# A change to a kernel

A Trainium2 kernel in raw Bass. Each change is traced through the code before it is run; then its result is given, and at the end why.

## The inputs

From the reference program:

~~~python
D_MODEL = 1024
BATCH = 1
SEQ = 512
DEPTH = 2
GRID_W = 64
CTX_LEN = 256
Q_BLOCK = 128
ROPE_BASE = 10000.0
EPS = 1e-6
NEG_INF = -1e30
MLA_HEADS = 8
MLA_Q_RANK = 256
MLA_KV_RANK = 128
MLA_NOPE = 64
MLA_ROPE = 32
MLA_V = 64
SWA_HEADS = 8
SWA_KV_HEADS = 2
SWA_DIM = 64
SWA_WINDOW = 128
NA_HEADS = 8
NA_DIM = 64
NA_KH = 8
NA_KW = 16
GQA_HEADS = 4
GQA_KV_HEADS = 2
GQA_DIM = 128
D_FF = 2816
CONV_W = 3
EVEN_MLA_IN = MLA_Q_RANK + MLA_KV_RANK + MLA_ROPE
EVEN_SWA_IN = (SWA_HEADS + 2 * SWA_KV_HEADS) * SWA_DIM
EVEN_IN = EVEN_MLA_IN + EVEN_SWA_IN
EVEN_MIX = MLA_HEADS * MLA_V + SWA_HEADS * SWA_DIM
ODD_NA_IN = 3 * NA_HEADS * NA_DIM
ODD_GQA_IN = (GQA_HEADS + 2 * GQA_KV_HEADS) * GQA_DIM
ODD_IN = ODD_NA_IN + ODD_GQA_IN
ODD_MIX = NA_HEADS * NA_DIM + GQA_HEADS * GQA_DIM
kernel_name = 'hybrid_mla_swa_natten_gqa_convffn_prefix'
~~~

The reference program's inputs, by name, type and shape:

~~~text
x: float32 [1, 512, 1024]
c: float32 [1, 1024]
ctx: float32 [1, 256, 1024]
c_ctx: float32 [1024]
ada_w: float32 [2, 1024, 6144]
ada_b: float32 [2, 6144]
pre_mix_g: float32 [2, 1024]
post_mix_g: float32 [2, 1024]
pre_ffn_g: float32 [2, 1024]
post_ffn_g: float32 [2, 1024]
ffn_up: float32 [2, 1024, 5632]
ffn_conv_w: float32 [2, 3, 2816]
ffn_conv_b: float32 [2, 2816]
ffn_down: float32 [2, 2816, 1024]
even_w_in: float32 [1, 1024, 1184]
even_w_out: float32 [1, 1024, 1024]
mla_q_norm_g: float32 [1, 256]
mla_w_uq: float32 [1, 256, 768]
mla_kv_norm_g: float32 [1, 128]
mla_w_ukv: float32 [1, 128, 1024]
swa_sink: float32 [1, 8]
odd_w_in: float32 [1, 1024, 2560]
odd_w_out: float32 [1, 1024, 1024]
na_rpb: float32 [1, 8, 15, 31]
gqa_q_g: float32 [1, 128]
gqa_k_g: float32 [1, 128]
~~~

## The kernel

This version passes the check below. Parts that the changes do not touch are left out, as marked.

~~~python
import math
from contextlib import ExitStack
import concourse.bass as bass
import numpy as np
from concourse import mybir
P = 128
D = 1024
LAT, CTX = 512, 256
ROWS = LAT + CTX
LT, NT = LAT // P, ROWS // P
KC = D // P
GRID_W = 64
# ... lines 13 to 15 left out
MLA_IN = Q_RANK + KV_RANK + ROPE_D
# ... lines 17 to 19 left out
FT = FF // P
ADA_COLS = 256
ADA_UNITS = 6 * D // ADA_COLS
ADA_FIRST = 2 * D // ADA_COLS
ADA_USES = (ADA_UNITS - ADA_FIRST) // 2
# ... lines 25 to 28 left out
NA_ROWS = 14
# ... lines 30 to 33 left out
    def inc(self, instruction):
        instruction.then_inc(self.sem, 1)
        self.n += 1
    def wait(self):
        self.eng.wait_ge(self.sem, self.term + self.n)
def run_loop(eng, first, last, body, chain=None, growth=0):
# ... lines 40 to 56 left out
        self.scale = d ** -0.5
        self.full = tiles == NT
# ... lines 59 to 62 left out
        halves, lat = ((0, 1, 2), (3, 4, 5)), ((0, 1), (2, 3))
# ... lines 64 to 67 left out
        self.first = int(name == "mla")
# ... lines 69 to 81 left out
    def unit(self, t):
        if self.name in ("mla", "gqa"):
            return (t, (0, 3), (3, 3)) if t < LT else (t, (4, 1), (5, 1))
        if self.name == "na":
            return t, (0, LT), (LT, NT - LT)
        if t >= LT:
            return t, (LT, 0), (LT, NT - LT)
        lo = max(t - 1, 0)
        return t, (lo, min(t + 2, LT) - lo), (LT, NT - LT)
# ... lines 91 to 97 left out
def build(nc, I, C, out):
# ... lines 99 to 110 left out
    with ctx:
# ... lines 112 to 115 left out
        G_EL, Y_EL = FT * ROWS, NT * D
# ... lines 117 to 119 left out
        act_hi, act_lo = sb("act_hi", [P, KC, ROWS], f32r), sb("act_lo", [P, KC, ROWS], f32r)
        w_raw = sb("w_raw", [P, 2, 2048])
        w_hi, w_lo = sb("w_hi", [P, 2, 2048], f32r), sb("w_lo", [P, 2, 2048], f32r)
# ... lines 123 to 140 left out
        ssy, ssx = sb("ssy", [P, 2, NT]), sb("ssx", [P, NT])
        rsy, rsx = sb("rsy", [P, NT]), sb("rsx", [P, NT])
# ... lines 143 to 146 left out
        Y = arena[:, G_EL:G_EL + Y_EL].rearrange("p (t d) -> p t d", t=NT)
# ... lines 148 to 152 left out
        mod_row = [[kilo(2 * m + v) for v in range(2)] for m in range(3)]
        x_in = [kilo(6), kilo(7)]
        x_new = [kilo(8), kilo(9)]
        h_tok = [kilo(10), kilo(11), kilo(14)]
# ... lines 157 to 163 left out
        def split(name, shape):
            n = math.prod(shape[1:])
            t = nc.alloc_sbuf_tensor_at(name, shape, f32r, offset=at[0])
            at[0] += 4 * n
            return t
# ... lines 169 to 208 left out
        def bank(b, n=512, off=0):
            return ps[:, b * 512 + off:b * 512 + off + n]
        c_in, const_in = sem("c_in"), sem("const_in")
        passed = sem("passed")
        sc_ready, ada_summed = sem("sc_ready"), sem("ada_summed")
        w_in = [sem("w_in0"), sem("w_in1")]
        w_in_late = [sem("w_in_late0"), sem("w_in_late1")]
        w_hi_done, w_lo_done = sem("w_hi_done"), sem("w_lo_done")
        ada_in = [sem("ada_in0"), sem("ada_in1")]
        ada_out = [sem("ada_out0"), sem("ada_out1")]
        mm_done = sem("mm_done")
        acc_evac = sem("acc_evac")
        t_done, t_hi, t_free = sem("t_done"), sem("t_hi"), sem("t_free")
# ... lines 222 to 224 left out
        mod_in, gain_in = sem("mod_in"), sem("gain_in")
        x_ld = [sem("x_ld0"), sem("x_ld1")]
        x_st = [sem("x_st0"), sem("x_st1")]
        sum_y, rs_y, x_added = sem("sum_y"), sem("rs_y"), sem("x_added")
        sum_x, rs_x, h_scaled, h_ready = sem("sum_x"), sem("rs_x"), sem("h_scaled"), sem("h_ready")
# ... lines 230 to 244 left out
        g_hi, g_lo = sem("g_hi"), sem("g_lo")
# ... lines 246 to 258 left out
        IN_CHUNKS = [[(0, MLA_IN, range(NT)), (MLA_IN, 512, range(NT)), (MLA_IN + 512, 256, range(NT))],
                     [(0, 512, range(LT)), (512, 512, range(NT)), (1024, 512, range(NT)),
                      (1536, 512, range(LT)), (2048, 512, range(NT))]]
        ROWT = [NT, LT]
# ... lines 263 to 336 left out
        def base(name, what):
            return BASE[name][what]
        PV0 = OL0 = 1
        ADA_IN0 = list(range(TURN0)) + list(range(TURN0 + NT, 22))
        def ada_round(layer, g):
            if layer == 0:
                return base("in0", "t") + ADA_IN0[g - ADA_FIRST]
            return base("up0", "t") + g
        def at_least(eng, sem, value):
            if not (isinstance(value, int) and value <= 0):
                eng.wait_ge(sem, value)
# ... lines 348 to 350 left out
        def wait_apart(eng, *waits):
            for s, v in waits:
                eng.wait_ge(s, v)
                eng.sem_inc(passed, 1)
        NORMS = {
            "norm0": (None, (0, 1), (0, 0), None, ("pre_mix_g", 0), None, None),
            "norm1": ((0, 2), (0, 4), (0, 3), ("post_mix_g", 0), ("pre_ffn_g", 0), None, 0),
            "norm2": ((0, 5), (1, 1), (1, 0), ("post_ffn_g", 0), ("pre_mix_g", 1), 0, 1),
            "norm3": ((1, 2), (1, 4), (1, 3), ("post_mix_g", 1), ("pre_ffn_g", 1), 1, 2),
            "norm4": ((1, 5), None, None, ("post_ffn_g", 1), None, 2, "out"),
        }
        NORM_TILES = {"norm0": NT, "norm1": N0, "norm2": NT, "norm3": N1, "norm4": N1}
        LATE = 4
        SPLIT_PLACE = {20: 17, 21: 18, 17: 19, 18: 20, 19: 21}
        def late_order(T):
            first = [(t, n) for t in range(2) for n in (20, 21, 18)] + [(t, 19) for t in range(2)]
            middle = [(t, n) for t in range(2, T - 2) for n in (18, 20, 21, 19)]
            return first + middle + [(t, n) for pair in ((18, 20), (21, 19)) for t in (T - 2, T - 1) for n in pair]
        def ends(order, t):
# ... lines 370 to 374 left out
        def out_order(T):
            first, last = ([(t, n) for n in range(2) for t in ts] for ts in ((0, 1), (T - 2, T - 1)))
            return first + [(t, n) for t in range(2, T - 2) for n in range(2)] + last
        def last_mm(name, t):
            T = NORM_TILES[name]
            order = late_order(T) if "down" in AFTER[name] else out_order(T)
            return base(name, "mm") - len(order) + ends(order, t)
        def first_slot_free(name):
            T = NORM_TILES[name]
            order = late_order(T) if "down" in AFTER[name] else out_order(T)
# ... lines 385 to 392 stand in the diff
            if k is None:
                return I["x"][0, t * P:(t + 1) * P, :] if t < LT else I["ctx"][0, (t - LT) * P:(t - LT + 1) * P, :]
# ... lines 395 to 398 left out
        def _(sp):
# ... lines 400 to 421 left out
            def ada_unit(layer, g, slot):
                v = I["ada_w"][layer].rearrange("(k p) c -> p k c", p=P)
                sp.dma_start(ada_raw[:, slot], v[:, :, ds(g * ADA_COLS, ADA_COLS)]).then_inc(ada_in[slot], 16)
                b = I["ada_b"][layer:layer + 1, ds(g * ADA_COLS, ADA_COLS)]
                sp.dma_start(late_bias[0:33:32, slot], b.to_broadcast([2, ADA_COLS])).then_inc(ada_in[slot], 16)
# ... lines 427 to 434 left out
            def mod_loads(name):
                gate, scale, shift = NORMS[name][:3]
# ... lines 437 to 439 left out
                for m, lc in enumerate((gate, scale, shift)):
                    if lc is None:
                        continue
                    for v in range(NORM_STREAMS[name]):
                        src = mods[lc[0], v:v + 1, lc[1] * D:(lc[1] + 1) * D]
                        sp.dma_start(mod_row[m][v], src.to_broadcast([P, D])).then_inc(mod_in, 16)
            def gain_loads(name):
                post, pre = NORMS[name][3:5]
# ... lines 448 to 454 stand in the diff
                    if t < 2 and NORMS[name][5] is not None:
                        for s in range(2):
                            sp.wait_ge(x_st[s], 16 * base(name, "xs") // 2)
                    if t >= 2 and NORMS[name][0] is None:
                        sp.wait_ge(h_scaled, base(name, "h") + t - 1)
                    elif t >= 2:
                        sp.wait_ge(x_added, base(name, "y") + t - 1)
                        q = t - 2
                        dst = out[0, q * P:(q + 1) * P, :] if st == "out" else xs[st][q * P:(q + 1) * P, :]
                        sp.dma_start(dst, x_new[q % 2]).then_inc(x_st[q % 2], 16)
                    if t < T:
                        sp.dma_start(x_in[t % 2], x_source(name, t)).then_inc(x_ld[t % 2], 16)
            def head_loads(name, a, before):
                def rows(src, c, n, tiles=NT):
                    return src[0:tiles * P, c:c + n].rearrange("(t p) c -> p t c", p=P)
                def load_v(p, s):
# ... lines 471 to 476 left out
                    if a.name == "swa":
                        dst, src = v[:, :, 0:64], rows(proj[0], p // 2 * 64 + MLA_IN + 640, 64)
                    elif a.name == "na":
                        dst, src = v, rows(proj[1], p * P + 1024, P)
# ... lines 481 to 571 left out
            for layer in range(2):
# ... lines 573 to 593 left out
                up, w_up, w_down = f"up{layer}", base(f"up{layer}", "w"), base(f"down{layer}", "w")
# ... lines 595 to 598 left out
                if layer == 0:
                    sp.wait_ge(x_added, base(nm, "y") + NT)
                    for g in range(2):
                        ada_unit(1, g, g)
                def up_trip(i):
# ... lines 604 to 614 stand in the diff
                        for k in range(2):
                            wait_apart(sp, (w_lo_done, i * 2 + (w0 + k - 1)))
                            down_unit(layer, i * 4 + 2 * k, half, (w0 + k) % 2)
                    if half:
                        sp.wait_ge(w_lo_done, w0 - 1)
                        for n in (20, 21):
# ... lines 621 to 633 stand in the diff
                        down_unit(layer, 2 * (19 - FT // 2), half, 1)
                    else:
                        sp.wait_ge(w_lo_done, w0 + FT // 2 - 1 - 1)
# ... lines 637 to 651 stand in the diff
                x_moves(nf, range(NORM_TILES[nf], NORM_TILES[nf] + 2))
                if layer == 0:
# ... lines 654 to 656 left out
        def _(pe):
# ... lines 658 to 690 left out
            def ada_across(r, slot, count):
                ring_free(r)
                pe.wait_ge(ada_summed, count)
                for v, half, row, cols in ADA_QUARTERS:
                    last = mm(bank(6 + slot, ADA_COLS)[row:row + 1, cols], ones[:, 0:1], ada_sum[:, v, cols],
                              start=True, stop=True)
                last.then_inc(t_done, 1)
            def turn(r, rb, srcs, pn=P):
# ... lines 699 to 705 left out
            def weights(u):
                pe.wait_ge(w_lo_done, u + 1)
            def norm_turn(name, t):
                pe.wait_ge(h_ready, base(name, "h") + t + 1)
                src = h_tok[t % (2 if name == "norm0" else 3)]
                for half in range(2):
                    r = base(name, "t") + 2 * t + half
                    turn(r, r, [src[:, (4 * half + k) * P:(4 * half + k + 1) * P] for k in range(4)])
            def first_norm_turns():
                for t in range(NT):
                    norm_turn("norm0", t)
                    if t:
                        pe.wait_ge(t_free, base("norm0", "t") + 2 * t)
                        first_tile(0, t - 1)
                pe.wait_ge(t_free, base("norm0", "t") + 2 * NT)
                first_tile(0, NT - 1)
            def turned(name, t):
# ... lines 723 to 735 stand in the diff
            def unit_mm(slot, tiles, kn, n, lhs, k0, start, stop, wk0=0, after=None, before=None):
                wh = w_hi[:, slot, :]
                wl = w_lo[:, slot, :]
                for b, t in enumerate(tiles):
                    if len(tiles) == 1:
# ... lines 741 to 753 left out
            def first_tile(layer, b):
                name = f"in{layer}"
                u = base(name, "w")
                _, cn, tiles = IN_CHUNKS[layer][0]
# ... lines 758 to 921 left out
            def out_projection(layer):
                name, nm = f"out{layer}", ("norm1", "norm3")[layer]
                u, ev = base(name, "w"), base(name, "ev")
                T = ROWT[layer]
                tiles = range(T)
                pe.wait_ge(o_lo, OL0 + base(name, "hd"))
                for n in range(2):
                    weights(u)
                    unit_mm(u % 2, tiles, 4, 512, (act_hi, act_lo), 4 * n, n == 0, n == 1)
# ... lines 931 to 952 stand in the diff
                            pe.wait_ge(acc_evac, base(name, "ev") - T + b + 1)
                        for k in range(KC):
                            cols = slice(half * 1024 + k * P, half * 1024 + (k + 1) * P)
                            last = three_moving(o, w_hi[:, j, cols], w_lo[:, j, cols],
                                                *(m[:, k, g * 256:(g + 1) * 256] for m in (act_hi, act_lo)),
                                                k == 0, k == KC - 1)
                        if g == T // 2 - 1:
                            last.then_inc(mm_done, 1)
# ... lines 961 to 977 left out
                def last_product(slot):
# ... lines 979 to 992 left out
                    for half in range(2):
                        passes(half, range(KC // 2, KC), bank(b + 2 * half), slice(0, LAT)).then_inc(mm_done, 1)
                def tile(i, k, free, ends=False):
                    pe.wait_ge(w_lo_done, i * 2 + (U0 + k + 1))
                    if free:
                        pe.wait_ge(gated, i * 2 + (F0 + k - 1))
                    if ends:
                        last_product(k)
# ... lines 1001 to 1020 stand in the diff
                name = f"down{layer}"
                U0, G0, ev = base(name, "w"), base(name, "g"), base(name, "ev")
                tiles = range(ROWT[layer])
                nf = ("norm2", "norm4")[layer]
                H = FT // 2
# ... lines 1026 to 1028 left out
                def late(t, n, stop):
                    pe.wait_ge(w_lo_done, U0 + split_place(n) + 1)
                    pe.wait_ge(g_lo, G0 + split_place(n) + 1)
                    s, at, k0 = late_home(n)
                    unit_mm(s, [t], 2, 512, (act_hi, act_lo), k0, False, stop, wk0=at // 512)
                for half in range(2):
                    def unit(i, k, start=False, stop=False):
                        n = half * H + 1 + k
                        place = split_place(i * 2 + n) if isinstance(i, int) else i * 2 + n
                        pe.wait_ge(w_lo_done, place + (U0 + 1))
                        pe.wait_ge(g_lo, place + (G0 + 1))
                        s = n % 2
                        unit_mm(s, tiles, 2, 512, (act_hi, act_lo), 2 * s, start, stop,
# ... lines 1042 to 1061 stand in the diff
                        if layer == 0:
                            ada_across(ada_round(1, FT + 1), 1, FT + 2)
                    for b in tiles:
                        last_use[b] = ev + b + 1
                    ev += len(tiles)
            pe.wait_ge(sc_ready, 1)
            mm(bank(0, 2)[0:2, :], silu[:, 0, 0:2], silu[:, 0, 0:2], start=True, stop=True).then_inc(pv_done, 1)
# ... lines 1069 to 1090 left out
        def _(act):
            A = nc.scalar.activation
            own = Chain(act, act_self)
            for dst, src in CVEC:
                act.dma_start(dst, src, allow_slow_non_contiguous=True).then_inc(c_in, 16)
            act.wait_ge(c_in, 16)
            A(cexp[:, :, :], cvec[:, :, :], ACT.Exp, scale=-1.0).then_inc(act_self, 1)
            own.n += 1
            for dst, src in FIRST:
                act.dma_start(dst, src, allow_slow_non_contiguous=True).then_inc(ident_in, 16)
            def split_hi(u, s, n, per=None):
                A(w_hi[:, s, 0:n], w_raw[:, s, 0:n], ACT.Copy).then_inc(w_hi_done, 1)
            def w_loaded(u):
# ... lines 1104 to 1110 stand in the diff
                    if n >= 2:
# ... lines 1112 to 1141 stand in the diff
            def in_projection(layer, sizes):
                W0 = base(f"in{layer}", "w")
# ... lines 1144 to 1150 stand in the diff
                def evict(c):
                    spec = IN_SPECS[layer][c]
                    n = spec["n"]
                    for x, t in enumerate(in_tiles(layer, c)):
                        ev, st, _, nsq = in_counts(layer, c, x)
                        act.wait_ge(mm_done, in_done(layer, c, x))
# ... lines 1157 to 1295 left out
                def step(i, k, half, c, w=1024, g=True):
                    n = c + k
                    done = (mm_done, i * (2 * T) + (M0 + (n + 1) * T))
                    if w:
                        wait_apart(act, done, (w_in[n % 2], i * 32 + 32 * ((U0 + n + 2) // 2 + 1) - loads_less(U0)))
                        split_hi(None, n % 2, w)
                    else:
                        wait_apart(act, done)
                    if g:
                        m = n + 2 - (H if n + 2 >= H and half is None else 0)
                        g_split(i * 4 + 2 * ((n + 2) % H if half is None else n + 2 - half * H), n % 2)
# ... lines 1307 to 1351 left out
        def _(dve):
# ... lines 1353 to 1371 left out
            def late_evac(r, slot, use):
                dve.wait_ge(t_done, r + 1)
                at_least(dve, ada_out[slot], (use - 1) * 16)
                for v, half, row, cols in ADA_QUARTERS:
                    to = slice(32 * v, 32 * v + 1)
                    last = V.tensor_add(late_row[to, slot, cols], bank(6 + slot, ADA_COLS)[row:row + 1, cols],
                                        late_bias[to, slot, cols])
                last.then_inc(t_free, 1)
            def modulation(name):
                gate, scale = NORMS[name][:2]
                y, h = gate is not None, scale is not None
                streams = range(NORM_STREAMS[name])
# ... lines 1384 to 1395 stand in the diff
                    for v in range(2):
                        w, x = ada_raw[:, slot, k, :], silu[:, k, v:v + 1]
# ... lines 1398 to 1404 left out
                        if k == KC - 1 and v == 1:
                            ins.then_inc(ada_summed, 1)
                        else:
                            own.inc(ins)
            def first_norm():
                T, T0, H0 = NT, base("norm0", "t"), base("norm0", "h")
# ... lines 1411 to 1422 left out
            def scale_h(name, q, x, h):
                V.scalar_tensor_tensor(out=h, in0=x, scalar=rsx[:, q:q + 1], in1=mod_row[1][q // LT],
                                       op0=ALU.mult, op1=ALU.mult).then_inc(h_scaled, 1)
            def shift_h(name, q, h):
                dve.wait_ge(h_scaled, base(name, "h") + q + 1)
                V.tensor_add(h, h, mod_row[2][q // LT]).then_inc(h_ready, 1)
            def split_h(name, q):
                for half in range(2):
                    r = base(name, "t") + 2 * q + half
                    dve.wait_ge(t_hi, base(name, "th") + 2 * q + half + 1)
                    cols = (slice(None), slice(4 * half, 4 * half + 4), slice(q * P, (q + 1) * P))
                    minus_hi(act_lo[cols], bank(6 + r % 2).rearrange("p (k r) -> p k r", k=4), act_hi[cols], t_free)
            def gate_first_half(name):
                T, E0 = NORM_TILES[name], base(name, "ev") - 2 * NORM_TILES[name]
                own.wait()
                for t in range(T):
                    dve.wait_ge(acc_evac, E0 + t + 1)
                    own.inc(V.tensor_mul(Y[:, t, 0:512], Y[:, t, 0:512], mod_row[0][t // LT][:, 0:512]))
            def norm(name, late=None):
# ... lines 1442 to 1470 stand in the diff
                dst = mla_in[t] if layer == 0 and c == 0 else stage[st % STAGES][:, 0:spec["n"]]
                dve.wait_ge(acc_evac, ev + 1)
                rotary = spec["rope"] is not None and t < LT
# ... lines 1474 to 1505 left out
                def split(n):
                    split_lo(W0 + n + 2, n % 2, sizes[n])
# ... lines 1508 to 1620 left out
            def feed_up(layer):
                name = f"up{layer}"
                M0, U0, F0, T0 = (base(name, k) for k in ("mm", "w", "f", "t"))
                full = layer == 0
# ... lines 1625 to 1627 left out
                def tile(i, k, size, ada=int(full)):
# ... lines 1629 to 1636 left out
                    for a, b in segments:
                        last = V.scalar_tensor_tensor(out=c[:, a:b - 1], in0=g[:, a + 1:b], scalar=prm[:, 0, 2:3],
# ... lines 1639 to 1641 left out
                    dve.wait_ge(mm_done, i * 4 + (M0 + 2 * k + 2))
                    dst = G[:, ds(i * 2 + k, 1), :].rearrange("p o r -> p (o r)")
                    if full:
                        V.tensor_mul(dst[:, LAT:ROWS], c[:, LAT:ROWS], bank(3 * k + 1, CTX, CTX))
# ... lines 1646 to 1658 stand in the diff
                        for n in range(2):
# ... lines 1660 to 1668 stand in the diff
                U0, G0 = base(name, "w"), base(name, "g")
                H = FT // 2
# ... lines 1671 to 1675 left out
                def step(i, k, c, half, w=1024, g=True):
                    n = c + k
                    if w:
                        split_lo(i * 2 + (U0 + n + 2), n % 2, w)
# ... lines 1680 to 1699 stand in the diff
                    place = split_place(n)
# ... lines 1701 to 1707 stand in the diff
            own.inc(V.memset(ones[:, :], 1.0))
            V.memset(mhalf[:, :], -0.5).then_inc(o_lo, 1)
# ... lines 1710 to 1715 left out
            V.tensor_mul(silu[:, :, 0:2], cvec[:, :, :], cexp[:, :, :]).then_inc(sc_ready, 1)
# ... lines 1717 to 1757 left out
        def _(pool):
            Q = nc.gpsimd
            own = Chain(pool, pool_self)
            def ada_store(layer, r, slot, g):
                pool.wait_ge(t_free, r + 1)
                src = late_row[0:33:32, slot, :] if layer else ada_row[:, slot, :]
                pool.dma_start(mods[layer, :, ds(g * ADA_COLS, ADA_COLS)], src)\
                    .then_inc(ada_out[slot], 16)
# ... lines 1766 to 1841 left out
            def attention(name, a):
# ... lines 1843 to 1851 left out
                for k, (p, u) in enumerate(a.steps):
                    n = len(keys_of(a.units[u]))
                    for x in range(2):
                        pool.wait_ge(rc_done, S0 + 2 * k + x + 1)
                        v = (sunk if a.name == "swa" else biased)[k % 2][x][:, ROWS - n * P:ROWS]
                        Q.tensor_scalar(v, v, rinv[:, k % 2, x:x + 1], 1.0, ALU.mult, ALU.mult).then_inc(p_scaled, 1)
# ... lines 1858 to 1864 left out
            norm("norm1")
# ... lines 1866 to 1872 stand in the diff
            pool.dma_start(rpb[:, 48:48 + 31], I["na_rpb"][0].rearrange("h r c -> (h r) c")).then_inc(tz_in, 16)
            pool.wait_ge(tz_in, 16)
            own.inc(Q.tensor_scalar(rpb[:, :], rpb[:, :], 1.0 / NA.scale, 1.0, ALU.mult, ALU.mult))
# ... lines 1876 to 1883 stand in the diff
            attention("gqa", GQA)
            norm("norm3")
            norm("norm4")
            for s in range(2):
                pool.wait_ge(x_st[s], 16 * total["xs"] // 2)
                pool.wait_ge(ada_out[s], 16 * (ADA_USES + ADA_UNITS // 2))
# ... lines 1890 to 1918 left out
    arrays, I, C = {}, {}, {}
# ... lines 1920 to 1933 left out
~~~

## The check

Each version is built for the chip and then run in the instruction-level simulator with its race detector on. The run must end, and the outputs must be finite and agree with the reference within bounds. A version can fail by a data race, a semaphore race, a deadlock, NaN or inf, wrong values, a read of memory that it has not written, or a refusal by the build. The simulator fills memory that was never written with NaN and refuses most reads of bytes that still belong to an earlier tile. The race detector takes semaphore waits and drains, with what follows from them, as order. Queue order serves between TensorE's matmuls and transposes, except in the row-tile case below; on another engine it does not order a compute instruction's write after an earlier compute instruction's read, whatever the distance. It also counts as data races, when nothing orders them, two engines on one PSUM bank and 32-partition quadrant, reads included; two matmuls from different row tiles of one tiling mode into one bank and quadrant; and two Pool instructions in which different Q7 cores both read or both write the same 16 partitions, the cores being counted from each operand's start partition. A wait on an engine's compute instruction covers its earlier compute instructions. Most reads of SBUF or PSUM bytes last written under another tensor's name are refused, padding included.

## Change 1, to the kernel above

~~~diff
--- before.py
+++ after.py
@@ -385,8 +385,13 @@
             return base(name, "mm") - len(order) + max(i for i, (_, n) in enumerate(order) if n % 2 == 0) + 1
         def loads_less(u):
             return 32 * (u >= base("in1", "w"))
-        IN1_START = [("turn", 3), (0, 0), (0, 1), (0, 2), (1, 0), ("turn", 4), (1, 1), (1, 2), ("turn", 5), (0, 3), (1, 3)]
+        TURNS_OUT = {NT: (6, 7, 9), LT: (5, 6)}
+        TURNS_DOWN = (12, 15, 19)
         AFTER = {"norm1": "out0", "norm2": "down0", "norm3": "out1", "norm4": "down1"}
+        def gain_home(name, n):
+            if name in ("norm2", "norm4"):
+                return Y[:, 2 * n:2 * n + 2, 512:1024]
+            return h_tok[n].rearrange("p (a c) -> p a c", a=2)
         NORM_STREAMS = {"norm0": 2, "norm1": 2, "norm2": 2, "norm3": 1, "norm4": 1}
         def x_source(name, t):
             k = NORMS[name][5]
@@ -448,7 +453,8 @@
                 for n, g in enumerate((post, pre)):
                     if g is not None:
                         src = I[g[0]][g[1]:g[1] + 1, :]
-                        sp.dma_start(h_tok[n], src.to_broadcast([P, D])).then_inc(gain_in, 16)
+                        src = src.to_broadcast([P, D]).rearrange("p (a c) -> p a c", a=2)
+                        sp.dma_start(gain_home(name, n), src).then_inc(gain_in, 16)
             def x_moves(name, tiles):
                 T, st = NORM_TILES[name], NORMS[name][6]
                 for t in tiles:
@@ -604,11 +610,12 @@
                     for k in range(2):
                         wait_apart(sp, (w_lo_done, i * 2 + (w_up + 2 + k - 1)))
                         up_unit(layer, i * 2 + (k + 2), k)
-                        if layer == 0 and not (isinstance(i, int) and i == k == 0):
-                            wait_apart(sp, (t_free, i * 2 + (base(up, "t") + k)))
-                            ada_unit(1, i * 2 + (k + 1), 1 - k)
+                        if layer == 0 and not (isinstance(i, int) and i * 2 + k < 3):
+                            wait_apart(sp, (t_free, i * 2 + (base(up, "t") + k - 2)))
+                            ada_unit(1, i * 2 + (k - 1), 1 - k)
                 up_trip(0)
-                run_loop(sp, 1, FT // 2 - 1, up_trip)
+                up_trip(1)
+                run_loop(sp, 2, FT // 2 - 1, up_trip)
                 for half in range(2):
                     w0 = w_down + half * (FT // 2)
                     def down_trip(i):
@@ -621,13 +628,16 @@
                             down_unit(layer, 2 * (n - FT // 2), half, n % 2, 1024)
                     down_trip(0)
                     if layer == half == 0:
-                        sp.wait_ge(t_free, ada_round(1, FT - 3) + 1)
-                        ada_unit(1, FT - 1, 1)
-                        for k in range(2):
-                            run_loop(sp, 1 + 2 * k, 3 + 2 * k, down_trip)
-                            sp.wait_ge(t_free, ada_round(1, FT - 2 + k) + 1)
-                            ada_unit(1, FT + k, k)
+                        for i in range(5):
+                            if i:
+                                down_trip(i)
+                            sp.wait_ge(t_free, ada_round(1, FT - 5 + i) + 1)
+                            ada_unit(1, FT - 3 + i, (FT - 3 + i) % 2)
                     else:
+                        if half:
+                            if layer == 0:
+                                sp.wait_ge(ada_summed, ADA_UNITS)
+                            gain_loads(nf)
                         run_loop(sp, 1, FT // 4 - half, down_trip)
                     if half:
                         sp.wait_ge(w_lo_done, w_down + split_place(17) + 1)
@@ -637,15 +647,14 @@
                         down_unit(layer, 4 * (FT // 4), half, (w0 + FT // 2 - 1) % 2)
                 sp.wait_ge(g_lo, base(f"down{layer}", "g") + 16)
                 mod_loads(nf)
+                sp.wait_ge(g_lo, base(f"down{layer}", "g") + 17)
+                x_moves(nf, range(2))
                 if layer == 0:
                     w_in1 = base("in1", "w")
                     units = [(I["odd_w_in"][0], 4 * n, 4, c, cn) for c, cn, _ in IN_CHUNKS[1] for n in range(2)]
                     units += [(I["odd_w_out"][0], 4 * n, 4, c, 512) for c in (0, 512) for n in range(2)]
                     for n in range(2):
                         k_unit(w_in1 + n, *units[n])
-                sp.wait_ge(g_lo, base(f"down{layer}", "g") + FT)
-                gain_loads(nf)
-                x_moves(nf, range(2))
                 x_moves(nf, range(2, NORM_TILES[nf]))
                 if layer == 0:
                     k_unit(w_in1 + 2, *units[2])
@@ -723,13 +732,18 @@
                 pe.wait_ge(t_free, base(name, "t") + 2 * (t + 1))
             def into_projection():
                 u = base("in1", "w")
-                for what, t in IN1_START:
-                    if what == "turn":
-                        norm_turn("norm2", t)
-                        continue
-                    weights(u + what)
+                def part(n, t):
+                    weights(u + n)
                     turned("norm2", t)
-                    unit_mm((u + what) % 2, [t], 4, 512, (act_hi, act_lo), 4 * what, what == 0, what == 1)
+                    unit_mm((u + n) % 2, [t], 4, 512, (act_hi, act_lo), 4 * n, n == 0, n == 1)
+                norm_turn("norm2", 3)
+                for t in range(LT):
+                    part(0, t)
+                norm_turn("norm2", 4)
+                part(1, 0)
+                norm_turn("norm2", 5)
+                for t in range(1, LT):
+                    part(1, t)
             last_use = [0] * 6
             def bank_free(b):
                 at_least(pe, acc_evac, last_use[b])
@@ -931,22 +945,22 @@
                     u += 1
                 for b in tiles:
                     last_use[b] = ev + b + 1
-                for t, n in out_order(T):
+                for i, (t, n) in enumerate(out_order(T)):
                     weights(u + n)
                     unit_mm((u + n) % 2, [t], 4, 512, (act_hi, act_lo), 4 * n, n == 0, n == 1)
-                    if n and t >= 3:
-                        norm_turn(nm, t - 3)
+                    if i in TURNS_OUT[T]:
+                        norm_turn(nm, TURNS_OUT[T].index(i))
                 for b in tiles:
                     last_use[b] = ev + T + b + 1
             def feed_up(layer):
                 name = f"up{layer}"
                 F0, U0, full = base(name, "f"), base(name, "w"), layer == 0
                 nm, T = ("norm1", "norm3")[layer], ROWT[layer]
-                def rows_product(j, g):
+                def rows_product(j, g, halves=(0, 1)):
                     weights(U0 + j)
                     for t in (2 * g, 2 * g + 1):
                         turned(nm, t)
-                    for half in range(2):
+                    for half in halves:
                         b = 3 * j + 2 * half if g < 2 else 3 * j + 1
                         o = bank(b, 256, 256 * g) if g < 2 else bank(b, CTX, CTX * half)
                         if b < T:
@@ -1001,20 +1015,25 @@
                     else:
                         product(0, k)
                         product(1, k)
-                    if full and not ends:
-                        ada_across(i * 2 + (base(name, "t") + k - 1), 1 - k, i * 2 + k)
-                todo = [(j, g) for g in range(T // 2) for j in range(2)]
-                for t in range(T - 3, T):
-                    if T == NT:
-                        rows_product(*todo.pop(0))
-                    norm_turn(nm, t)
-                    if T == LT and t > T - 3:
-                        rows_product(*todo.pop(0))
-                for j, g in todo:
-                    rows_product(j, g)
+                    if full and not (isinstance(i, int) and i * 2 + k < 3):
+                        ada_across(i * 2 + (base(name, "t") + k - 3), 1 - k, i * 2 + (k - 2))
                 if full:
-                    ada_across(base(name, "t"), 0, 1)
-                run_loop(pe, 1, FT // 2 - 1, lambda i: [tile(i, k, True) for k in range(2)])
+                    norm_turn(nm, 3)
+                    rows_product(0, 0)
+                    rows_product(0, 1)
+                else:
+                    rows_product(0, 0)
+                norm_turn(nm, T - 2)
+                rows_product(1, 0, (0,))
+                norm_turn(nm, T - 1)
+                rows_product(1, 0, (1,))
+                rows_product(0, T // 2 - 1)
+                if full:
+                    rows_product(1, 1)
+                rows_product(1, T // 2 - 1)
+                for k in range(2):
+                    tile(1, k, True)
+                run_loop(pe, 2, FT // 2 - 1, lambda i: [tile(i, k, True) for k in range(2)])
                 tile(FT // 2 - 1, 0, True)
                 tile(FT // 2 - 1, 1, True, True)
             def feed_down(layer):
@@ -1042,20 +1061,19 @@
                                 before=None if half or not start else up_banks)
                     unit(0, -1, start=True)
                     if layer == half == 0:
-                        ada_across(ada_round(1, FT - 2), 0, FT - 1)
-                    run_loop(pe, 0, 2, lambda i: [unit(i, k) for k in range(2)])
-                    if layer == half == 0:
-                        ada_across(ada_round(1, FT - 1), 1, FT)
-                    run_loop(pe, 2, (H - 3) // 2 - half, lambda i: [unit(i, k) for k in range(2)])
-                    if layer == half == 0:
-                        ada_across(ada_round(1, FT), 0, FT + 1)
+                        for i in range((H - 3) // 2):
+                            unit(i, 0)
+                            unit(i, 1)
+                            ada_across(ada_round(1, FT - 3 + i), (FT - 3 + i) % 2, FT - 2 + i)
+                    else:
+                        run_loop(pe, 0, (H - 3) // 2 - half, lambda i: [unit(i, k) for k in range(2)])
                     if half:
                         order = late_order(len(tiles))
                         for i, (t, n) in enumerate(order):
                             done = ends(order, t) == i + 1
                             late(t, n, done)
-                            if nf == "norm2" and t >= 3 and done:
-                                norm_turn(nf, t - 3)
+                            if nf == "norm2" and i in TURNS_DOWN:
+                                norm_turn(nf, TURNS_DOWN.index(i))
                     else:
                         unit((H - 3) // 2, 0)
                         unit((H - 3) // 2, 1, stop=True)
@@ -1104,7 +1122,7 @@
                 act.wait_ge(w_in[u % 2], 32 * (u // 2 + 1) - loads_less(u))
             def norm(name, late=None):
                 y, h = NORMS[name][0] is not None, NORMS[name][1] is not None
-                T, depth = NORM_TILES[name], 3 if NORMS[name][0] is not None else 2
+                T = NORM_TILES[name]
                 squared = []
                 def square(src, sum_, sem_, count):
                     n = len(squared)
@@ -1112,30 +1130,65 @@
                         act.wait_ge(*squared[n - 2])
                     squared.append((sem_, count))
                     A(kilo(12 + n % 2)[:, 0:src.shape[-1]], src, ACT.Square, accum_out=sum_).then_inc(sem_, 1)
-                if y:
-                    act.wait_ge(g_lo, base(name, "g"))
-                for t in range(T + depth):
-                    if T - 1 <= t <= T and late is not None:
-                        late(t - T + 1)
-                    if h and 1 <= t <= T:
-                        q = t - 1
-                        if y:
-                            act.wait_ge(x_added, base(name, "y") + q + 1)
-                            src = x_new[q % 2]
-                        else:
-                            act.wait_ge(x_ld[q % 2], 16 * (base(name, "xl") // 2 + q // 2 + 1))
-                            src = x_in[q % 2]
-                        square(src, ssx[:, q:q + 1], sum_x, base(name, "h") + q + 1)
-                    if y and t < T:
-                        act.wait_ge(mm_done, last_mm(name, t))
-                        square(bank(t), ssy[:, 1, t:t + 1], sum_y, base(name, "y") + t + 1)
-                    if h and t >= depth:
-                        q = t - depth
-                        for half in range(2):
-                            r = base(name, "t") + 2 * q + half
-                            act.wait_ge(t_done, r + 1)
-                            A(act_hi[:, 4 * half:4 * half + 4, q * P:(q + 1) * P],
-                              bank(6 + r % 2).rearrange("p (k r) -> p k r", k=4), ACT.Copy).then_inc(t_hi, 1)
+                def square_x(q):
+                    if y:
+                        act.wait_ge(x_added, base(name, "y") + q + 1)
+                        src = x_new[q % 2]
+                    else:
+                        act.wait_ge(x_ld[q % 2], 16 * (base(name, "xl") // 2 + q // 2 + 1))
+                        src = x_in[q % 2]
+                    square(src, ssx[:, q:q + 1], sum_x, base(name, "h") + q + 1)
+                def square_y(t):
+                    act.wait_ge(mm_done, last_mm(name, t))
+                    square(bank(t), ssy[:, 1, t:t + 1], sum_y, base(name, "y") + t + 1)
+                def turned_hi(q):
+                    for half in range(2):
+                        r = base(name, "t") + 2 * q + half
+                        act.wait_ge(t_done, r + 1)
+                        A(act_hi[:, 4 * half:4 * half + 4, q * P:(q + 1) * P],
+                          bank(6 + r % 2).rearrange("p (k r) -> p k r", k=4), ACT.Copy).then_inc(t_hi, 1)
+                if not y:
+                    for t in range(T + 2):
+                        if 1 <= t <= T:
+                            square_x(t - 1)
+                        if t >= 2:
+                            turned_hi(t - 2)
+                    return
+                act.wait_ge(g_lo, base(name, "g"))
+                if not h:
+                    for t in range(T):
+                        square_y(t)
+                    return
+                square_y(0)
+                square_y(1)
+                square_x(0)
+                square_x(1)
+                if T == NT:
+                    square_y(2)
+                    turned_hi(0)
+                    square_x(2)
+                    turned_hi(1)
+                    square_y(3)
+                    square_x(3)
+                    late(0)
+                    turned_hi(2)
+                    square_y(4)
+                    square_y(5)
+                    turned_hi(3)
+                    square_x(4)
+                    late(1)
+                    square_x(5)
+                else:
+                    late(0)
+                    turned_hi(0)
+                    square_y(2)
+                    turned_hi(1)
+                    square_y(3)
+                    late(1)
+                    square_x(2)
+                    square_x(3)
+                turned_hi(T - 2)
+                turned_hi(T - 1)
             def first_half(t):
                 A(Y[:, t, 0:512], bank(t), ACT.Copy)
                 A(bank(t), bank(t), ACT.Square, accum_out=ssy[:, 0, t:t + 1]).then_inc(acc_evac, 1)
@@ -1144,7 +1197,7 @@
                 def split(n):
                     c = n // 2 if n // 2 < len(IN_CHUNKS[layer]) else 2 * (n - len(IN_CHUNKS[layer])) - 2
                     tiles = in_tiles(layer, c)
-                    other = 0 if c >= 3 and layer == 0 or n % 2 else 1 if layer and c == 0 else len(tiles)
+                    other = 0 if c >= 3 and layer == 0 or n % 2 else len(tiles)
                     act.wait_ge(mm_done, in_done(layer, c, len(tiles) - 1) - other)
                     w_loaded(W0 + n + 2)
                     split_hi(None, (W0 + n) % 2, sizes[n])
@@ -1384,12 +1437,13 @@
                 dve.wait_ge(mod_in, 16 * (base(name, "mod") + len(streams) * (y + 2 * h)))
                 dve.wait_ge(gain_in, 16 * (base(name, "gain") + y + h))
                 for v in streams:
+                    gate_, scale_ = (mod_row[m][v].rearrange("p (a c) -> p a c", a=2) for m in range(2))
                     if y:
-                        own.inc(V.scalar_tensor_tensor(out=mod_row[0][v], in0=mod_row[0][v], scalar=math.sqrt(D),
-                                                       in1=h_tok[0], op0=ALU.mult, op1=ALU.mult))
+                        own.inc(V.scalar_tensor_tensor(out=gate_, in0=gate_, scalar=math.sqrt(D),
+                                                       in1=gain_home(name, 0), op0=ALU.mult, op1=ALU.mult))
                     if h:
-                        own.inc(V.scalar_tensor_tensor(out=mod_row[1][v], in0=mod_row[1][v], scalar=1.0,
-                                                       in1=h_tok[1], op0=ALU.add, op1=ALU.mult))
+                        own.inc(V.scalar_tensor_tensor(out=scale_, in0=scale_, scalar=1.0,
+                                                       in1=gain_home(name, 1), op0=ALU.add, op1=ALU.mult))
             def ada_multiply(slot, use):
                 dve.wait_ge(ada_in[slot], (use - ADA_USES) * 32)
                 for k in range(KC):
@@ -1442,29 +1496,72 @@
                 h, T, T0 = NORMS[name][1] is not None, NORM_TILES[name], base(name, "t")
                 H0, Y0, xl, st = (base(name, k) for k in ("h", "y", "xl", "xs"))
                 own.wait()
-                for t in range(T + 3):
-                    if T - 1 <= t <= T and late is not None:
-                        late(t - T + 1)
-                    if t < T:
-                        dve.wait_ge(sum_y, Y0 + t + 1)
-                        V.tensor_mul(Y[:, t, 512:1024], bank(t), mod_row[0][t // LT][:, 512:1024]).then_inc(acc_evac, 1)
-                    if h and 1 <= t <= T:
-                        q = t - 1
-                        dve.wait_ge(rs_x, H0 + q + 1)
-                        if q >= 3:
-                            dve.wait_ge(t_done, T0 + 2 * (q - 3) + 2)
-                        scale_h(name, q, x_new[q % 2], h_tok[q % 3])
-                    if t < T:
-                        dve.wait_ge(acc_evac, base(name, "ev") - T + t + 1)
-                        dve.wait_ge(rs_y, Y0 + t + 1)
-                        dve.wait_ge(x_ld[t % 2], 16 * (xl // 2 + t // 2 + 1))
-                        at_least(dve, x_st[t % 2], 16 * (st // 2 + t // 2))
-                        V.scalar_tensor_tensor(out=x_new[t % 2], in0=Y[:, t, :], scalar=rsy[:, t:t + 1],
-                                               in1=x_in[t % 2], op0=ALU.mult, op1=ALU.add).then_inc(x_added, 1)
-                    if h and 1 <= t <= T:
-                        shift_h(name, t - 1, h_tok[(t - 1) % 3])
-                    if h and t >= 3:
-                        split_h(name, t - 3)
+                def gate(t):
+                    dve.wait_ge(sum_y, Y0 + t + 1)
+                    V.tensor_mul(Y[:, t, 512:1024], bank(t), mod_row[0][t // LT][:, 512:1024]).then_inc(acc_evac, 1)
+                def add(t):
+                    dve.wait_ge(acc_evac, base(name, "ev") - T + t + 1)
+                    dve.wait_ge(rs_y, Y0 + t + 1)
+                    dve.wait_ge(x_ld[t % 2], 16 * (xl // 2 + t // 2 + 1))
+                    at_least(dve, x_st[t % 2], 16 * (st // 2 + t // 2))
+                    V.scalar_tensor_tensor(out=x_new[t % 2], in0=Y[:, t, :], scalar=rsy[:, t:t + 1],
+                                           in1=x_in[t % 2], op0=ALU.mult, op1=ALU.add).then_inc(x_added, 1)
+                def scale(q):
+                    dve.wait_ge(rs_x, H0 + q + 1)
+                    if q >= 3:
+                        dve.wait_ge(t_done, T0 + 2 * (q - 3) + 2)
+                    scale_h(name, q, x_new[q % 2], h_tok[q % 3])
+                def shift(q):
+                    shift_h(name, q, h_tok[q % 3])
+                def split(q):
+                    split_h(name, q)
+                gate(0)
+                add(0)
+                gate(1)
+                add(1)
+                if not h:
+                    for t in range(2, T):
+                        gate(t)
+                        add(t)
+                    return
+                scale(0)
+                shift(0)
+                scale(1)
+                shift(1)
+                if T == NT:
+                    gate(2)
+                    split(0)
+                    add(2)
+                    split(1)
+                    gate(3)
+                    add(3)
+                    scale(2)
+                    shift(2)
+                    scale(3)
+                    shift(3)
+                    split(2)
+                    late(0)
+                    gate(4)
+                    add(4)
+                    split(3)
+                    gate(5)
+                    add(5)
+                    late(1)
+                else:
+                    split(0)
+                    late(0)
+                    gate(2)
+                    split(1)
+                    add(2)
+                    gate(3)
+                    add(3)
+                    late(1)
+                scale(T - 2)
+                shift(T - 2)
+                scale(T - 1)
+                shift(T - 1)
+                split(T - 2)
+                split(T - 1)
             def finish(layer, c, x, t):
                 spec = IN_SPECS[layer][c]
                 ev, st, done, nsq = in_counts(layer, c, x)
@@ -1646,13 +1743,14 @@
                     V.tensor_mul(dst[:, 0:LAT], c[:, 0:LAT], bank(3 * k + 2)).then_inc(gated, 1)
                     split_lo(i * 2 + (U0 + k + 2), k, size)
                     if ada:
-                        if not (isinstance(i, int) and i == k == 0):
-                            late_evac(i * 2 + (T0 + k - 1), 1 - k, i + (ADA_USES + k))
+                        if not (isinstance(i, int) and i * 2 + k < 3):
+                            late_evac(i * 2 + (T0 + k - 3), 1 - k, i + (ADA_USES - 1 + k))
                         if ada == 1:
-                            ada_multiply(k, i + (ADA_USES + 1))
-                for k in range(2):
-                    tile(0, k, 2048)
-                run_loop(dve, 1, FT // 2 - 1, lambda i: [tile(i, k, 2048) for k in range(2)], own,
+                            ada_multiply(k, i + ADA_USES)
+                for i in range(2):
+                    for k in range(2):
+                        tile(i, k, 2048, int(full and i > 0))
+                run_loop(dve, 2, FT // 2 - 1, lambda i: [tile(i, k, 2048) for k in range(2)], own,
                          2 * (2 + 2 * KC - 1) if full else 2)
                 for k in range(2):
                     if k:
@@ -1660,9 +1758,7 @@
                             dve.wait_ge(g_hi, base(f"down{layer}", "g") + n + 1)
                             chunks = slice(2 * n, 2 * n + 2)
                             minus_hi(act_lo[:, chunks, 0:cols], G[:, chunks, 0:cols], act_hi[:, chunks, 0:cols], g_lo)
-                    tile(FT // 2 - 1, k, 1024, 2 * full if k == 0 else 0)
-                if full:
-                    ada_multiply(0, ADA_USES + FT // 2)
+                    tile(FT // 2 - 1, k, 1024, (1 + k) * full)
             def feed_down(layer):
                 name = f"down{layer}"
                 cols = ROWS if layer == 0 else LAT
@@ -1680,20 +1776,21 @@
                     if g:
                         g_split(i * 2 + (n + 2), i * 4 + 2 * ((n + 2) % H if half is None else n + 2 - half * H),
                                 n % 2)
-                def ada_turn(g):
-                    if layer == 0:
+                def ada_next(g):
+                    if g > FT - 3:
                         late_evac(ada_round(1, g - 1), (g - 1) % 2, (g - 1) // 2 + ADA_USES + 1)
-                        if g < ADA_UNITS:
-                            ada_multiply(g % 2, g // 2 + ADA_USES + 1)
-                for first, last, g in ((0, 1, FT - 1), (1, 3, FT), (3, 4, None)):
-                    run_loop(dve, first, last, lambda i: [step(i, k, 0, 0) for k in range(2)])
-                    if g is not None:
-                        ada_turn(g)
-                step(0, 0, 8, 0)
-                ada_turn(FT + 1)
-                step(0, 0, 9, None)
-                step(0, 0, 10, None)
-                ada_turn(FT + 2)
+                    if g < ADA_UNITS:
+                        ada_multiply(g % 2, g // 2 + ADA_USES + 1)
+                if layer == 0:
+                    for n in range(11):
+                        step(0, 0, n, 0 if n < 9 else None)
+                        if n % 2 == 0:
+                            ada_next(FT - 3 + n // 2)
+                else:
+                    run_loop(dve, 0, 4, lambda i: [step(i, k, 0, 0) for k in range(2)])
+                    step(0, 0, 8, 0)
+                    step(0, 0, 9, None)
+                    step(0, 0, 10, None)
                 run_loop(dve, 0, 2, lambda i: [step(i, k, 11, 1) for k in range(2)])
                 for n in (20, 21, 17, 18, 19):
                     s, at, k0 = late_home(n)
@@ -1701,7 +1798,8 @@
                     dve.wait_ge(w_hi_done, U0 + place + 1)
                     minus_hi(w_lo[:, s, at:at + 1024], w_raw[:, s, at:at + 1024], w_hi[:, s, at:at + 1024], w_lo_done)
                     g_split(place, 2 * (n - H), s, k0)
-                modulation(("norm2", "norm4")[layer])
+                    if n == 18:
+                        modulation(("norm2", "norm4")[layer])
                 gate_first_half(("norm2", "norm4")[layer])
             own.inc(V.memset(silu[:, :, :], 0.0))
             V.memset(wide_row, 0.0).then_inc(wide_clear, 1)
@@ -1866,7 +1964,7 @@
             T0 = base("up0", "t")
             for g in range(2):
                 ada_store(1, T0 + g, g, g)
-            run_loop(pool, 0, FT // 2 - 1, lambda i: [ada_store(1, i * 2 + (T0 + 2 + k), k, i * 2 + (2 + k))
+            run_loop(pool, 0, FT // 2 - 2, lambda i: [ada_store(1, i * 2 + (T0 + 2 + k), k, i * 2 + (2 + k))
                                                       for k in range(2)])
             own.inc(Q.memset(rpb[:, :], 0.0))
             own.wait()
@@ -1876,8 +1974,8 @@
             own.wait()
             pool.dma_start(toeplitz[:, :].rearrange("r (c x) -> r c x", x=TZ_W),
                            rpb[:, 0:TZ_W].unsqueeze(1).to_broadcast([8 * 15, GRID_W, TZ_W])).then_inc(tz_out, 16)
-            for k in range(2):
-                ada_store(1, T0 + FT + k, k, FT + k)
+            for g in range(FT - 2, ADA_UNITS):
+                ada_store(1, T0 + g, g % 2, g)
             norm("norm2")
             in_projection(1)
             attention("na", NA)
~~~

### Trace

1. Hunks, in order.
   - `IN1_START` goes; `TURNS_OUT`, `TURNS_DOWN` and `gain_home` come. The norm2/norm4 gains move from `h_tok` to `Y[:, 0:4, 512:1024]`.
   - SP: ada prefetch two rounds later; gains loaded in down half 1; `x_moves(nf, range(2))` after `g_lo` 17.
   - PE: new orders in `into_projection`, `out_projection`, `feed_up`, `feed_down`.
   - ACT and DVE: norm schedules written out; the split's `other` becomes `len(tiles)`.
   - DVE: 3-D modulation operands, ada shifted by two, `modulation` after n == 18.
   - Pool: stores 2..19 in the loop, then 20..23.

2. Ada in the up phase, with j = 2i+k. SP from j=3 waits `t_free` for T0+j-2 and loads unit j-1 into slot 1-k. At j=3 that is unit 2 in slot 0, after unit 0 was evacuated. At j=19 it is unit 18 after unit 16. DVE multiplies unit j-2 with `use` i+8: unit 0 at j=2 has use 9, and (use-8)*32 = 32, two DMAs. It evacuates unit j-3 at j>=3: j=3 gives use 1+8-1+1 = 9, right. PE `ada_across` takes round j-3, slot 1-k, count j-2: unit 0, slot 0, count 1 at j=3. At tile(10,0) the units are 17 (across, evacuation) and 18 (multiply); at tile(10,1) 18 is crossed and evacuated. `(1+k)*full` gives 1 then 2, so no multiply follows at k=1. All counts meet.

3. Ada in down half 0. SP loads 19..23 behind `t_free` of 17..21. DVE `ada_next` runs at n = 0,2,..,10: multiply 19, then evacuate 19 and multiply 20, up to evacuate 23. PE crosses 19+i after unit 2i+2, count 20+i, and 23 with count 24. Could they wait in a circle? DVE step n splits weights n+2 and needs unit n finished; the crossing after unit 2i+2 needs the multiply made after step 2i. For SP at i=4: weights 8 and 9 are issued, then evacuation of 21 (DVE n=6) is awaited; step 6 splits weight 8, already issued. Unit 23 is needed only at n=8. No circle. Each multiply follows the previous evacuation, so `ada_sum` is not overwritten under PE.

4. Does anything still live in the new gain home? Norm1's adds read `Y`, and SP waits `x_added` NT before the first ada loads. For layer 0 SP adds `sp.wait_ge(ada_summed, ADA_UNITS)`; that count covers layer 1's 24 units, so if the raw ada buffer shares `Y` (allocation left out) its last read is past. `first_half` and `gate_first_half` touch columns 0:512 only, the gains 512:1024. Readers: `modulation` waits `gain_in`; `norm` calls `own.wait()` before `gate(0)` overwrites those columns, which covers the same-engine write-after-read. The 3-D views are [P,2,512] on all operands. Norm4 loads only n=0.

5. Is `x_in` free at `g_lo` 17? If the 1024-element kilos start the arena (the line is left out), kilos 6 and 7 span elements 6144..8191. A `G` chunk is 768 elements, so these are chunks 8..10; in half 1, unit 15 reads 8 and 9, unit 16 reads 10 and 11, and place 16 gives count 17. The constant fits exactly, and the old 16 for `mod_row` covers kilos 0..5, chunks 0..7. `modulation` after n == 18 needs `mod_in`: SP has issued weight 19 after the lo split of 17, then waits counts 16 and 17, below the 20 DVE has by then. No circle.

6. Norm with T=6. Out order: tile 0 ends at index 2, 1 at 3, 2 at 5, 3 at 7, 4 at 10, 5 at 11. Turns stand after 6, 7, 9. Turn 0 needs `shift(0)`; DVE has gates and adds 0 and 1, then scales and shifts 0 and 1. ACT has squares y0, y1, x0, x1, y2, then `turned_hi(0)`. Turn 1 needs the ring free through `split(0)`, placed right after `gate(2)`. Turn 2 follows index 9, just when slot 0 is free for `late(0)`.

7. Pool's order is left out, so both natural orders are tried. If rs_x(t-1) comes before rs_y(t): `add(5)` needs rs_x4, hence ACT x4 after y5 and `turned_hi(3)`, hence turn 3, which needs `shift(3)` and `split(2)`, both earlier on DVE. If rs_y(t) comes first: `scale(3)` needs y4, hence ACT `late(0)` and `turned_hi(2)`, hence turn 2 and `shift(2)`, earlier; index 10 follows turn 2. Both finish.

8. Buffer reuse there. `add(2)` rewrites `x_new[0]` after `scale(0)` read it; `shift(0)` waited `h_scaled` 1, and rs_x covers ACT's read. `scale(q>=3)` keeps its `t_done` wait for `h_tok`. `turned_hi(q)` overwrites tile q of `act_hi` only after turn q, which PE issues after that tile's last product; the wait on the turn covers the earlier matmuls. For down, indices 12, 15, 19 follow tile ends 6, 7, 11.

9. T=4: turns after 5 and 6; slot 0 is free at index 5, so `late(0)` before `turned_hi(0)` on ACT does not block. `split(1)` needs y2 (index 6), which follows turn 0. rs_y3 needs x2, after ACT y3 and `late(1)`; `add(2)` is earlier. It finishes.

10. `feed_up` with split halves: `rows_product(1, 0, (0,))` uses bank 3 and `(1,)` bank 5, behind gate 3 and, for T=6, gate 5; the group at offset 256 starts only after the group at offset 0 has closed. As the Trainium skill's PSUM page puts it, `first_mm` clears bits, not data, so the finished half survives. `mm_done` comes only from the last g, still slot 0 before slot 1. Every (j, g, half) occurs once: for T=6 (0,0),(0,1),(1,0) in halves,(0,2),(1,1),(1,2).

11. `into_projection`: parts (0,0..3), then (1,0..3). Counting per tile and unit, as `last_mm` does, the split for n=0 waits last done minus 4, which is exactly part (0,3). The old minus 1 fitted the old order ending (0,3),(1,3). Part (1,0) needs `late(1)`, before `scale(4)` on DVE and so before turn 4's input. Whether a left-out line still names `IN1_START` cannot be seen; the adjusted `other` argues that its consumers were updated.

12. Pool stores 0 and 1, 2..19 and 20..23 cover each unit once, slots g%2. Weighing: no cycle, stale count or uncovered overwrite was found. The riskiest new access is the gain DMA into `Y`, closed by `ada_summed` at 24 and by `own.wait()`. What remains is in unseen aliases. The forecast is a pass.

Verdict before the run: it passes the check (chance of passing: 83 in 100).

### Result

The version failed with a data race.

~~~text
RaceCondition: Single-core race (core 0)
READ(w_hi) without proper synchronization with prior op WRITE(w_hi) which is Activation instruction #489, but this READ is only synchronized with Activation instructions through #486.
Prior Instruction I-9753 : ACT Activation out=[dt.float32r@w_hi_set+2048:[[4096, 128], [1, 1024]]] in=[dt.float32@w_raw_set+2048:[[4096, 128], [1, 1024]], 0, 1, 0] func=ActivationFunctionType.Copy  update:S[w_hi_done]++1
Current Instruction I-5468 :  PE Matmult wait:S[g_lo]>=R[PE_tmp_5465] out=[dt.float32@ps_set:[[4096, 128], [1, 512]]] in=[dt.float32r@w_hi_set+2048:[[4096, 128], [1, 512]], dt.float32r@act_hi_set+1536:[[6144, 128], [1, 128]]] start_tensor_calc=False stop_tensor_calc=False tile_size=(128, 128) tile_position=(0, 0) 
~~~

## Trying a fix

The matmul reads `w_hi` slot 1 and the first rows of activation chunk 2, so it opens a down unit of odd number. Its `g_lo` wait takes a register, so it stands in a `run_loop`. The missed writer is Activation #489; PE is ordered only through #486. In half 1, `n` is 12 + k, so i = 2, k = 1 is unit 17. `SPLIT_PLACE` puts units 20, 21, 17 at places 17, 18, 19, but `unit` maps the place only for an integer `i`. With a register it waits for place 17, unit 20's split, two places early; likely two Activation instructions per place make the gap of three. Before, `run_loop(pe, 2, (H - 3) // 2 - half, ...)` had one trip here, likely called with an integer. The change's merged loop from 0 lost that. Unit 17 needs an integer `i` in both layers. Both waits then become right; mapping a register inside `unit` would need selection at run time.

~~~diff
--- before.py
+++ after.py
@@ -1067,5 +1067,8 @@
                             ada_across(ada_round(1, FT - 3 + i), (FT - 3 + i) % 2, FT - 2 + i)
                     else:
-                        run_loop(pe, 0, (H - 3) // 2 - half, lambda i: [unit(i, k) for k in range(2)])
+                        run_loop(pe, 0, (H - 3) // 2 - 2 * half, lambda i: [unit(i, k) for k in range(2)])
+                        if half:
+                            for k in range(2):
+                                unit((H - 3) // 2 - 2, k)
                     if half:
                         order = late_order(len(tiles))
~~~

In half 1 the loop covers units 12 to 15, and integer calls cover 16 and 17. Unit 17 then waits for count 20 on `w_lo_done` and `g_lo`, past its own splits. DVE reaches place 19 before `modulation`, so the later wait closes no circle. Half 0 of layer 1 keeps four trips, and unit and `mm_done` counts stay the same. The remaining risk is a second fault in the rewritten norms or the new gain home that this race hid. Chance of passing: 80 in 100.

The patched version passed the check.

The pass fits the cause: with integer indices, unit 17 waits for its own splits. How `run_loop` calls a single trip was guessed and stays unseen. The patch cures the fault (it was not run on a chip) and adds only the missing order. It gives up one looped trip, now written out; the rest of the change stays. Restoring the split of the loop at 2 in half 1 would be another place to mend.

## Why change 1 failed

The rule is in the kernel's own line `place = split_place(i * 2 + n) if isinstance(i, int) else i * 2 + n`: a register index skips the permuted place. Before the change, the trip that reaches unit 17 stood alone and so presumably got a plain int. A chip would be harmed: the Trainium skill's overview page says that engines synchronize only through semaphores, so PE can multiply by weights not yet replaced.

The trace in hindsight. No step visited the merged half-1 loop in `feed_down`. Step 1 filed the hunk under "new orders", step 3 traced only its half-0 branch, and step 12 then claimed that no stale count was found.

The merge was taken as neutral. Running the new loop by hand to its last trip, and asking at each trip whether `i` is an int or a register, would have met the printed `isinstance(i, int)` test. Step 5's count of 20 is one short: `modulation` follows n == 18, whose place is 20, so DVE has reached 21 by then; its conclusion stands. The patched version, which changes only this loop, passes.

To carry over. When loops are merged or their bounds widened, check each trip for an index that the body treats differently as a Python int than as a register. Here a permuted place applied only to ints, so the trip that reached unit 17 waited for another unit's split.
